# A change to a kernel

A Trainium2 kernel in raw Bass. Each change is traced through the code before it is run; then its result is given, and at the end why.

## The inputs

From the reference program:

~~~python
D_MODEL = 1024
BATCH = 1
SEQ = 256
DEPTH = 2
GRID_W = 64
D_MIX = D_MODEL
GROUP_W = D_MIX // 4
HEAD_DIM = 64
CONV_A_WIDTH = 31
GQA_HEADS = GROUP_W // HEAD_DIM
GQA_KV_HEADS = 2
CHUNK = 128
SGU_GROUPS = GROUP_W // HEAD_DIM
SGU_GROUP_DIM = GROUP_W // SGU_GROUPS
MLA_HEADS = GROUP_W // HEAD_DIM
MLA_Q_LORA = 3 * D_MODEL // 16
MLA_KV_LORA = D_MODEL // 8
MLA_NOPE = 64
MLA_ROPE = 32
MLA_V = GROUP_W // MLA_HEADS
Q_BLOCK = 128
ROPE_THETA = 10000.0
D_FF = 2816
FFN_CONV_WIDTH = 3
DEEPNORM_ALPHA = (2 * DEPTH) ** 0.25
DEEPNORM_BETA = (8 * DEPTH) ** -0.25
LN_EPS = 1e-5
RMS_EPS = 1e-6
SPLIT_SIZES = (2 * GROUP_W,
               GQA_HEADS * HEAD_DIM,
               GQA_KV_HEADS * HEAD_DIM,
               GQA_KV_HEADS * HEAD_DIM,
               2 * GROUP_W,
               MLA_Q_LORA,
               MLA_KV_LORA,
               MLA_ROPE)
D_IN_PROJ = sum(SPLIT_SIZES)
FFN_RESIDUAL = 0.5
SSD_HEADS = 16
SSD_HEAD_DIM = 64
SSD_GROUPS = 2
BLOCK = 128
def setup_inputs(seed=0):
    out = dict(first_inputs(seed))
    for name, value in second_inputs(seed + 1).items():
        if name != "x":
            out[name + "_2"] = value
    return out
def setup_inputs(seed=0):
    import zlib
    import numpy as np
    out = dict(_drawn_inputs(seed))
    spreads = {}
    factors = {'conv_a_b': 6.826,
     'ln_a_g': 8.0,
     'ln_a_b': 8.0,
     'qk_norm_q': 8.0,
     'qk_norm_k': 8.0,
     'sgu_ln_g': 8.0,
     'sgu_ln_b': 8.0,
     'sgu_b': 8.0,
     'mla_q_norm': 8.0,
     'mla_kv_norm': 8.0,
     'ffn_conv_b': 5.047,
     'mem_norm_2': 7.318,
     'mem_knorm_2': 8.0,
     'ssd_conv_b_2': 3.876,
     'attn_bqkv_2': 4.558,
     'attn_qnorm_2': 7.924,
     'attn_knorm_2': 8.0,
     'attn_sinks_2': 117.503,
     'attn_bo_2': 4.145,
     'xattn_norm_2': 8.0,
     'xattn_qnorm_2': 8.0}
    for name, (base, spread) in spreads.items():
        noise = np.random.default_rng([zlib.crc32(name.encode()), seed]).standard_normal(out[name].shape)
        drawn = base * np.exp(spread * noise) if base else spread * noise
        out[name] = __import__('jax').numpy.asarray(drawn.astype(out[name].dtype))
    for name, factor in factors.items():
        out[name] = (out[name] * factor).astype(out[name].dtype)
    return out
~~~

## The kernel

This version passes the check below. Parts that the changes do not touch are left out, as marked.

~~~python
from contextlib import ExitStack
import numpy as np
import concourse.bass as bass
from concourse import mybir
ALU = mybir.AluOpType
ACT = mybir.ActivationFunctionType
F32 = mybir.dt.float32
F32R = mybir.dt.float32r
AX_X = mybir.AxisListType.X
P = 128
T = 256
TT = T // P
D = 1024
KT = D // P
HALF = 512
# ... lines 16 to 18 left out
UNIT = 2048
RING = 3
# ... lines 21 to 31 left out
MASKED = -1e30
def constant_columns():
# ... lines 34 to 40 stand in the diff
        out[name] = (at, w)
        at += w
    return out, at
def constants():
    cols, total = constant_columns()
    c = np.zeros((P, total), np.float32)
    def put(name, a):
        at, w = cols[name]
        a = np.asarray(a, np.float32)
        c[:a.shape[0], at:at + w] = a
    def rope(head_dim, t):
# ... lines 52 to 56 left out
        cos = np.zeros((head_dim, len(t)), np.float32)
        sin = np.zeros((head_dim, len(t)), np.float32)
        rot = np.zeros((head_dim, head_dim), np.float32)
# ... lines 60 to 69 left out
    eye = np.eye(P)
# ... lines 71 to 75 left out
    cos, sin, rot = rope(64, t)
    put("rope_cos", np.tile(cos, (2, 1)))
    put("rope_sin", np.tile(sin, (2, 1)))
    rot2 = np.kron(np.eye(2), rot)
    put("rot_q", rot2.T)
    for v in range(2):
        dup = np.zeros((P, P))
        for b in range(2):
            dup[64 * b:64 * b + 64, 64 * v:64 * v + 64] = np.eye(64)
# ... lines 85 to 96 stand in the diff
    k = np.arange(2 * P)[None, :]
    dist = i + P - k
    ok = (dist >= 0) & (dist < P)
    band = np.where(ok, dist, -MASKED)
    put("band", np.concatenate([band[:, P:], band], axis=1))
    put("pool_count", np.tile(np.concatenate(
        [np.float32(1) / np.minimum(t[:POOL_PAD] + 1, w).astype(np.float32) for w in POOL_WINDOWS])[None], (P, 1)))
    put("slopes", np.tile(np.repeat([-2.0 ** (-8.0 * (h + 1) / 16) for h in range(16)], TT)[None], (P, 1)))
# ... lines 105 to 122 left out
        at = 0
# ... lines 124 to 128 left out
RAW_UNITS = {"mla0": "m0.mv", "mla1": "m1.mv", "pool": "spo3"}
IN_ORDER = (0, 1, 2, 3, 6, 7, 4, 5)
OUT_ORDER = (1, 2, 3, 0)
# ... lines 132 to 134 left out
SSD_OUT_ORDER = (4, 5, 6, 7, 0, 1, 2, 3)
# ... lines 136 to 138 left out
        out += [(f"{tag}.gate{c}", 1), (f"{tag}.up{c}", 1), (f"{tag}.down{c - 1}", 1)]
    return out + [(f"{tag}.down{NCHUNK - 1}", 1)]
# ... lines 141 to 147 stand in the diff
        units += ffn_units(f"ffn1.{l}")
        if l == 0:
            units += [(f"ssd{j}", 1) for j in SSD_ORDER] + [("pool", 1)] + [(f"ssdout{j}", 1) for j in SSD_OUT_ORDER]
        else:
            units += [(f"qkv{j}", 1) for j in QKV_ORDER] + [(f"swaout{j}", 1) for j in range(4)]
# ... lines 153 to 155 left out
    place, landed, q = {}, [0] * RING, 0
    for n, (name, dmas) in enumerate(units):
        landed[n % RING] += 16 * dmas
        raw = name in RAW_UNITS
        place[name] = (n, n % RING, landed[n % RING], None if raw else q)
# ... lines 161 to 165 left out
    def next(self, sem, k=1):
        key = id(sem)
        self.value[key] = self.value.get(key, 0) + k
        if self.turn is None:
            return self.value[key]
        assert key in self.per, "a semaphore that the loop doesn't declare"
        return self.turn * self.per[key] + self.value[key]
# ... lines 173 to 184 left out
    def claim(self, bank, name):
        self.fills[bank] += 1
        assert name not in self.of, name
        self.of[name] = (bank, self.fills[bank])
        return self.fills[bank]
def attention_heads(kind, buf, l=0):
    heads = []
# ... lines 192 to 223 left out
def mixed_block_kernel(nc, inp, consts, mem_dram, out, upto=None):
    cols, ncols = constant_columns()
    ngroups, prow = parameter_rows()
    place = weight_units()
    names = Names()
    with ExitStack() as ctx:
        def sb(name, shape, dt=F32):
            return ctx.enter_context(nc.sbuf_tensor(name, shape, dt))
        def sem(name):
            return ctx.enter_context(nc.semaphore(name))
        bank = [ctx.enter_context(nc.psum_tensor(f"bank{b}", [P, HALF], F32)) for b in range(8)]
        raw = sb("raw", [P, RING, UNIT])
# ... lines 236 to 240 left out
        act_hi = sb("act_hi", [P, 2, 2, T], F32R)
        act_lo = sb("act_lo", [P, 2, 2, T], F32R)
        mix = sb("mix", [P, 2 * KT, T])
# ... lines 244 to 247 left out
        wide = sb("wide", [P, 2, D])
        st = sb("st", [P, 64])
        eps = sb("eps", [P, 4])
        bn = sb("bn", [P, TT, 2, 6])
        mv = sb("mv", [P, TT, 2])
        sd = sb("sd", [P, TT])
        rs = sb("rs", [P, 4])
# ... lines 255 to 305 left out
        c_s = carve("mixer", TT, 256)
        sgu_wt = carve("mixer", 4, P)
        sgu_ln = carve("mixer", 2, 256)
        sgu_b = carve("mixer", 2, P, at=0)
# ... lines 310 to 320 stand in the diff
        m_dev = carve("mixer", TT)
# ... lines 322 to 370 left out
        def cst(name):
            a, w = cols[name]
            return con[:, a:a + w]
# ... lines 374 to 379 left out
        act_split = sem("act_split")
# ... lines 381 to 384 left out
        unit_passed = sem("unit_passed")
        bank_full = [sem(f"bank_full{b}") for b in range(8)]
# ... lines 387 to 395 left out
        wide_in = sem("wide_in")
        wide_used = sem("wide_used")
        x_done = sem("x_done")
        small_in = sem("small_in")
        z_ready = sem("z_ready")
        sd_ready = sem("sd_ready")
        var_ready = sem("var_ready")
        center_ready = sem("center_ready")
        silu_ready = sem("silu_ready")
        conv_ready = sem("conv_ready")
# ... lines 406 to 408 left out
        sq_ready = sem("sq_ready")
# ... lines 410 to 416 stand in the diff
        sv_ready = sem("sv_ready")
# ... lines 418 to 431 left out
        vec_step = sem("vec_step")
# ... lines 433 to 435 left out
        xlo_ready = sem("xlo_ready")
# ... lines 437 to 442 stand in the diff
        RESIDUAL |= {("xattn_norm_2", 0): ("ssd.out", 1.0), ("xattn_norm_2", 1): ("swa.out", 1.0)}
        RESIDUAL |= {("ffn2_norm_2", l): (f"xo{l}", 1.0) for l in range(2)}
        RESIDUAL |= {("ffn1_norm_2", 1): ("ffn2.0", "r"), ("store", 0): ("ffn2.1", "r")}
        RESIDUAL |= {("mix", l): (f"m{l}.out", None) for l in range(2)}
        RESIDUAL |= {("ffn", l): (f"conv{l}", None) for l in range(2)}
        AFTER = {name: key for key, (name, _) in RESIDUAL.items()}
        DEFERRED = [("ffn2_norm_2", 0), ("ffn1_norm_2", 1), ("ffn2_norm_2", 1), ("xattn_norm_2", 0), ("xattn_norm_2", 1)]
        ORDER = [(tt, h) for tt in range(TT) for h in range(2)]
# ... lines 451 to 485 left out
        SMALL_AT, at = {}, 0
# ... lines 487 to 518 left out
        def _(pe):
            seen = Count()
            mm = pe.matmul
            def claim(b, name):
                n = names.claim(b, name)
                if n >= 2:
                    pe.wait_ge(bank_drained[b], n - 1)
                return bank[b]
            def taken(name):
                b, n = names.of[name]
                pe.wait_ge(bank_drained[b], n)
# ... lines 530 to 608 left out
            NEXT_FFN = {f"mix{l}": f"conv{l}" for l in range(2)} | {"ffn1": "ffn1.0", "ffn1_norm_21": "ffn1.1"}
# ... lines 610 to 635 left out
            def finish_rows(tag, bank_done):
# ... lines 637 to 650 left out
                nxt = NEXT_FFN.get(f"{key[0]}{key[1]}")
# ... lines 652 to 665 left out
            act = (act_hi, act_lo)
            def out_banks(tag):
# ... lines 668 to 675 stand in the diff
                def rows_of(tt, h):
# ... lines 677 to 686 left out
            def out_rows(units, tag):
                out_banks(tag)
                for u in range(len(units)):
                    rows_of = out_unit(units, u)
# ... lines 691 to 730 left out
            def ffn_any(tag, prev, scaled):
# ... lines 732 to 754 left out
                def down(k, c, turns, last=False):
# ... lines 756 to 758 left out
                    def rows_of(tt, h):
# ... lines 760 to 836 left out
            def mixer(l):
# ... lines 838 to 886 left out
                def scores(p):
                    for i in range(2):
                        claim(i, f"{t}.s{p}{i}")
                    for tt in range(TT):
                        for i in range(2):
                            dst = bank[i][:, T * tt:T * tt + T]
                            if p < 2:
                                r = 64 * i
# ... lines 895 to 903 stand in the diff
                    pe.wait_ge(prob_ready, seen.next(prob_ready))
# ... lines 905 to 913 left out
                def outputs(p):
# ... lines 915 to 924 left out
                def branch_c():
# ... lines 926 to 935 left out
                def mean_a():
                    pe.wait_ge(conv_ready, seen.next(conv_ready))
                    claim(0, f"{t}.amean")
                    for j in range(2):
                        ins = mm(bank[0][:, 0:T], cst("mean256"), a_acc[:, j, :], start=j == 0, stop=j == 1)
                    ins.then_inc(bank_full[0], 1)
                def variance_a():
                    pe.wait_ge(asq_ready, seen.next(asq_ready))
                    claim(1, f"{t}.avar")
                    for j in range(2):
                        ins = mm(bank[1][:, 0:T], cst("mean256"), a_sq[:, j, :], start=j == 0, stop=j == 1)
                    ins.then_inc(bank_full[1], 1)
                pe.wait_ge(rot_ready, seen.next(rot_ready))
# ... lines 949 to 952 left out
                uq, uq2 = w[:, 0:384], w[0:64, 384:768]
                ukv, sw = w[:, 768:1280], w[:, 1280:1792]
                claim(4, f"{t}.sw")
                for g in range(4):
                    ins = first(pe.transpose(bank[4][:, P * g:P * g + P], sw[:, P * g:P * g + P], ident))
# ... lines 958 to 1021 stand in the diff
                turned("mix_norm_20")
# ... lines 1023 to 1086 left out
                def outputs(g):
# ... lines 1088 to 1195 left out
                def turn_probs(p):
                    pe.wait_ge(prob_ready, seen.next(prob_ready))
                    for e in range(2):
                        claim(2 + e, f"w.p{p}{e}")
                        for i in range(3):
                            ins = pe.transpose(bank[2 + e][:, P * i:P * i + P],
                                               w_prob[:, 2 * (p % 3) + e, P * i:P * i + P], ident)
                        ins.then_inc(bank_full[2 + e], 1)
# ... lines 1204 to 1288 left out
        def _(act):
            seen = Count()
            def step(ins):
                ins.then_inc(act_step, 1)
                act.wait_ge(act_step, seen.next(act_step))
            def full(name):
                b, n = names.of[name]
                act.wait_ge(bank_full[b], n)
                return bank[b]
            def taken(name):
                b, n = names.of[name]
                act.wait_ge(bank_drained[b], n)
            def drained(name, ins):
                ins.then_inc(bank_drained[names.of[name][0]], 1)
            def copy(dst, src):
                return act.activation(dst, src, ACT.Copy)
            split_next = [0]
            def split():
                q = split_next[0]
                split_next[0] += 1
                slot, value, begun, n = split_waits(q)
                act.wait_ge(landed[slot], value)
                if begun is not None:
                    act.wait_ge(unit_passed, begun)
                copy(w_hi[:, q % RING, 0:n], raw[:, slot, 0:n]).then_inc(hi_ready, 1)
# ... lines 1314 to 1471 left out
            def attention(heads, tag, behind={}):
                def result(h):
                    d = heads[h]
                    if d["last"]:
                        g = sum(e["last"] for e in heads[:h])
                        b = full(f"{tag}.o{g}")
                        if len(d["v"]) == 2:
                            drained(f"{tag}.o{g}", copy(mix[:, d["tile"]:d["tile"] + 2, :], b[:, :]))
                        else:
                            drained(f"{tag}.o{g}", copy(mix[:, d["tile"], :], b[:, 0:T]))
# ... lines 1482 to 1504 left out
            def mixer(l):
# ... lines 1506 to 1549 left out
                def turned_pair(p):
                    for i in range(2):
                        b = full(f"{t}.p{p}{i}")
                        drained(f"{t}.p{p}{i}", copy(prob_t[:, i, :], b[:, :]))
# ... lines 1554 to 1560 stand in the diff
                def deviation_a():
                    b = full(f"{t}.avar")
                    drained(f"{t}.avar", act.activation(a_sd[:, :], b[:, 0:T], ACT.Sqrt, bias=eps[:, 0:1]))
                def activate_a():
                    act.wait_ge(anorm_ready, seen.next(anorm_ready))
                    for j in range(2):
                        ins = act.activation(mix[:, j, :], a_acc[:, j, :], ACT.Silu,
                                             scale=par_col("ln_a_g", 2 * l + j), bias=par_col("ln_a_b", 2 * l + j))
# ... lines 1569 to 1608 stand in the diff
                    b = full(f"sp{k}")
# ... lines 1610 to 1614 left out
                    drained(f"sp{k}", ins)
                def turned_inputs(tt):
                    for h in range(2):
                        b = full(f"sxt{tt}{h}")
                        drained(f"sxt{tt}{h}", copy(s_xtok[:, tt, HALF * h:HALF * h + HALF], b[:, :]))
                def decays(hp):
                    taken(f"srow{hp}")
                    act.activation(s_seg[:, hp % 2, :], s_seg[:, hp % 2, :], ACT.Exp).then_inc(seg_exp, 1)
# ... lines 1623 to 1750 left out
                def turned_pair(p):
                    for e in range(2):
                        b = full(f"w.p{p}{e}")
                        drained(f"w.p{p}{e}", copy(w_pt[:, e, :], b[:, 0:3 * P]))
                def result(p):
                    act.wait_ge(even_rows, seen.next(even_rows))
                    b = full(f"w.o{p}")
                    drained(f"w.o{p}", copy(mix[:, p, :], b[:, 0:T]))
# ... lines 1759 to 1807 left out
        def _(dve):
            seen = Count()
            def step(ins):
                ins.then_inc(vec_step, 1)
                dve.wait_ge(vec_step, seen.next(vec_step))
            def full(name):
                b, n = names.of[name]
                dve.wait_ge(bank_full[b], n)
                return bank[b]
            def taken(name):
                b, n = names.of[name]
                dve.wait_ge(bank_drained[b], n)
            def drained(name, ins):
                ins.then_inc(bank_drained[names.of[name][0]], 1)
            def stt(out, in0, scalar, in1, op0, op1):
                return dve.scalar_tensor_tensor(out=out, in0=in0, scalar=scalar, in1=in1, op0=op0, op1=op1)
            def tt_(out, in0, in1, op):
                return dve.tensor_tensor(out=out, in0=in0, in1=in1, op=op)
            def spread(ap, n):
                return ap.unsqueeze(1).broadcast_to([ap.shape[0], n, ap.shape[1]])
            def over(ap, n):
                return ap.unsqueeze(2).broadcast_to([ap.shape[0], ap.shape[1], n])
            def two(ap):
                return ap.rearrange("p (a b) -> p a b", a=2)
            split_next = [0]
            split_late = []
            def split():
                q = split_next[0]
                split_next[0] += 1
                slot, _, _, n = split_waits(q)
                dve.wait_ge(hi_ready, q + 1)
                tt_(w_lo[:, q % RING, 0:n], raw[:, slot, 0:n], w_hi[:, q % RING, 0:n].bitcast(F32),
                    ALU.subtract).then_inc(unit_split, 1)
# ... lines 1841 to 1889 left out
            def stats_half(tt, h, src):
                dve.bn_stats(bn[:, tt, h, :], src[:, HALF * h:HALF * h + HALF]).then_inc(vec_step, 1)
                seen.next(vec_step)
            def aggregate(tt):
                dve.wait_ge(vec_step, seen.next(vec_step, 0))
                dve.bn_aggr(mv[:, tt, :], bn[:, tt, :, :]).then_inc(var_ready, 1)
            def inverse(tt):
                dve.wait_ge(sd_ready, seen.next(sd_ready))
                step(dve.reciprocal(rs[:, tt:tt + 1], sd[:, tt:tt + 1]))
            def center_scale(tt, dst, src):
                inverse(tt)
                return dve.tensor_scalar(dst, src, mv[:, tt, 0:1], rs[:, tt:tt + 1], ALU.subtract, ALU.mult)
            def head_norm(tag, h, raw, dst, gain, done):
# ... lines 1903 to 1908 left out
            def start():
# ... lines 1910 to 1940 left out
                def cols(name, l):
                    g, at, _ = prow[name]
                    return par[:, g, at + KT * l:at + KT * l + KT]
# ... lines 1944 to 2100 left out
            def attention(heads, tag, behind={}):
# ... lines 2102 to 2111 left out
                def finish(h):
                    d = heads[h]
                    taken(f"{tag}.s{h}")
                    step(dve.reciprocal(rsum[:, h % 2, :], expsum[:, h % 2, :]))
                    for t in range(TT):
                        part = prob[:, h % 2, d["at"][t]:d["at"][t] + d["keys"][t]]
                        ins = dve.tensor_scalar(part, part, rsum[:, h % 2, t:t + 1], None, ALU.mult)
                    ins.then_inc(prob_ready, 1)
                maxima(0)
                for h in range(len(heads)):
                    if h + 1 < len(heads):
                        maxima(h + 1)
                    finish(h)
                    if h in behind:
# ... lines 2126 to 2133 stand in the diff
                taken(f"{t}.a")
                g = prow[f"conv_a_w{l}"][0]
                for j in range(2):
                    dve.tensor_scalar(a_acc[:, j, :], a_pad[:, j, 0:T], par[:, g, j:j + 1],
                                      par_col("conv_a_b", 2 * l + j), ALU.mult, ALU.add).then_inc(vec_step, 1)
                done = seen.next(vec_step, 2)
                def taps(tap0, turns, done):
                    with dve.Fori(0, turns, 1) as i:
                        for k in range(2):
                            for j in range(2):
                                dve.wait_ge(vec_step, i * 4 + done - 1 + 2 * k + j)
                                stt(a_acc[:, j, :], a_pad[:, j, bass.ds(i * 2 + tap0 + k, T)],
                                    par[:, g, bass.ds(i * 4 + 2 * (tap0 + k) + j, 1)], a_acc[:, j, :],
                                    ALU.mult, ALU.add).then_inc(vec_step, 1)
# ... lines 2148 to 2150 left out
                def more_taps(tap0, turns):
                    taps(tap0, turns, seen.next(vec_step, 0))
                split()
# ... lines 2154 to 2159 stand in the diff
                step(dve.reciprocal(g_sd[:, 2, :], g_sd[:, 2, :]))
                taken(f"{t}.kv")
                stt(g_raw[:, 2, :], g_raw[:, 2, :], par_col("qk_norm_k", l), g_sd[:, 2, :],
# ... lines 2163 to 2169 stand in the diff
                b = full(f"{t}.krot")
                drained(f"{t}.krot", tt_(g_sd[:, 0:2, :], two(b[:, :]), spread(cst("rope_sin"), 2), ALU.mult))
                b = full(f"{t}.kdup")
                drained(f"{t}.kdup", tt_(g_k[:, :, :], two(b[:, :]), spread(cst("rope_cos"), 2), ALU.mult))
                taken(f"{t}.kdup")
                tt_(g_q[:, :, :], g_q[:, :, :], g_t[:, :, :], ALU.add)
                tt_(g_k[:, :, :], g_k[:, :, :], g_sd[:, 0:2, :], ALU.add).then_inc(rot_ready, 1)
# ... lines 2177 to 2193 left out
                def finish(p):
# ... lines 2195 to 2203 left out
                def value_stats():
                    taken(f"{t}.sv")
                    for tt in range(TT):
                        ins = dve.bn_stats(bn[:, tt, 0, :], c_s[:, tt, :])
                    step(ins)
# ... lines 2209 to 2234 stand in the diff
                    drained(f"{t}.c", tt_(g_t[:, :, :].rearrange("p j (n c) -> p j n c", n=TT),
                                          b[:, :].rearrange("p (j n c) -> p j n c", j=2, n=TT),
                                          sgu_b[:, :, :].unsqueeze(2).broadcast_to([P, 2, TT, P]), ALU.add))
                    taken(f"{t}.c")
                    step(tt_(mix[:, 4:6, :], g_t[:, :, :], c_u[:, :, :], ALU.mult))
                def center_a():
                    b = full(f"{t}.amean")
                    drained(f"{t}.amean", tt_(a_acc[:, :, :], a_acc[:, :, :], spread(b[:, 0:T], 2), ALU.subtract))
                def scale_a():
                    taken(f"{t}.avar")
                    step(dve.reciprocal(a_sd[:, :], a_sd[:, :]))
                    tt_(a_acc[:, :, :], a_acc[:, :, :], spread(a_sd[:, :], 2), ALU.mult).then_inc(anorm_ready, 1)
                def operand(u, *what):
                    for w in what:
                        taken(f"{t}.{w}")
                    if u >= 2:
# ... lines 2251 to 2287 stand in the diff
                for j in range(6):
# ... lines 2289 to 2302 left out
                dve.wait_ge(small_in, SMALL_AT["ssd"])
# ... lines 2304 to 2484 left out
                def operand(u):
                    for j in range(2):
                        taken(f"w.o{2 * u + j}")
                    if u >= 2:
                        dve.wait_ge(unit_passed, place[f"swaout{u - 2}"][0] + 2)
                    split_operand(u % 2, mix[:, 2 * u:2 * u + 2, :])
# ... lines 2491 to 2543 left out
        def _(pool):
            seen = Count()
            def step(ins):
                ins.then_inc(pool_step, 1)
                pool.wait_ge(pool_step, seen.next(pool_step))
            def full(name):
                b, n = names.of[name]
                pool.wait_ge(bank_full[b], n)
            def load_wide(gain, bias):
                for i, src in enumerate((gain, bias)):
                    pool.dma_start(wide[:, i, :], src.partition_broadcast(P)).then_inc(wide_in, 16)
                seen.next(wide_in, 32)
            def apply_wide(next_load, z_count, behind):
# ... lines 2557 to 2564 left out
                ins.then_inc(x_done, 1)
                pool.wait_ge(x_done, seen.next(x_done))
                pool.sem_inc(wide_used, 1)
                load_wide(*next_load)
            def start():
                pool.wait_ge(x_in, 16 * TT)
                load_wide(inp["ln_in_g"], inp["ln_in_b"])
                seen.next(z_ready, TT)
                pool.wait_ge(mem_ready, 4)
                pool.dma_start(mem_dram[0], work[:, WORK - 4096:WORK - 2048]).then_inc(mem_out, 16)
                for j in range(4):
# ... lines 2576 to 2582 stand in the diff
                    for i in range(2):
                        pool.dma_start(wide[0:16, i, :],
                                       consts[0:16, cols["pick"][0] + D * i:cols["pick"][0] + D * i + D]
                                       ).then_inc(wide_in, 16)
# ... lines 2587 to 2595 stand in the diff
                t = f"m{l}"
                full(f"{t}.a")
                pool.wait_ge(mem_out, 32)
                for i, name in enumerate(("sgu_ln_g", "sgu_ln_b")):
                    pool.dma_start(sgu_ln[:, i, :], inp[name][l].partition_broadcast(P)).then_inc(small_in, 16)
                b, n = names.of[f"{t}.a"]
                pool.wait_ge(bank_drained[b], n)
# ... lines 2603 to 2614 stand in the diff
                    pool.dma_start(s_head[:, i, :], inp[name][0].partition_broadcast(P)).then_inc(small_in, 16)
# ... lines 2616 to 2618 left out
                def skip():
                    pool.wait_ge(small_in, SMALL_AT["ssd"])
# ... lines 2621 to 2663 left out
        def _(sp):
# ... lines 2665 to 2688 left out
            def start():
                sp.dma_start(memx[:, :, :], inp["mem_2"][0].rearrange("(t p) d -> p t d", p=P)).then_inc(memx_in, 16)
                sp.wait_ge(stage_clear, 1)
                for dst, src in stage_loads(True):
                    sp.dma_start(dst, src).then_inc(early_in, 16)
                late, sent = stage_loads(False), 0
                for j in range(8):
                    columns(f"mem{j}", inp["mem_wkv_2"], 256 * j, 256)
                    if j == 2:
                        for tt in range(TT):
                            sp.dma_start(x[:, tt, :], inp["x"][0, P * tt:P * tt + P, :]).then_inc(x_in, 16)
                    if j >= 2:
                        upto_row = STAGE_DMAS * (j - 1) // 6
                        for dst, src in late[sent:upto_row]:
                            sp.dma_start(dst, src).then_inc(stage_in, 16)
                        sent = upto_row
            def mixer(l):
                w = inp["w_in"][l]
                for j in IN_ORDER:
# ... lines 2708 to 2716 stand in the diff
                    rows(f"out{l}.{j}", inp["w_out"][l], 2 * P * j)
            def stream_ffn(tag, w_up, w_down):
                up = w_up.rearrange("(k p) n -> p k n", p=P)
                down = w_down.rearrange("(r p) n -> p r n", p=P)
                _, s0, _, q0 = place[f"{tag}.gate0"]
                columns(f"{tag}.gate0", w_up, 0, 256)
                columns(f"{tag}.up0", w_up, DFF, 256)
                def load(k, i, dst_rows, src):
                    s = (s0 + k) % RING
                    sp.wait_ge(unit_split, q0 + k - RING + 1 if i is None else i * 6 + q0 + k - RING + 1)
                    sp.dma_start(raw[:, s, :].rearrange("p (a b) -> p a b", a=dst_rows), src).then_inc(landed[s], 16)
# ... lines 2728 to 2736 left out
            def ffn(kind, l):
# ... lines 2738 to 2782 left out
    inp = {n: nc.dram_tensor(f"in_{n}", arrays[f"in_{n}"].shape, F32, kind="ExternalInput").ap() for n in INPUTS}
# ... lines 2784 to 2796 left out
~~~

## The check

Each version is built for the chip and then run in the instruction-level simulator with its race detector on. The run must end, and the outputs must be finite and agree with the reference within bounds. A version can fail by a data race, a semaphore race, a deadlock, NaN or inf, wrong values, a read of memory that it has not written, or a refusal by the build. The simulator fills memory that was never written with NaN and refuses most reads of bytes that still belong to an earlier tile.

## Change 1, to the kernel above

~~~diff
--- before.py
+++ after.py
@@ -34,7 +34,7 @@
     widths = [("ident", 128), ("ones", 128), ("mean256", 128), ("mean64", 128),
               ("rope_cos", 256), ("rope_sin", 256), ("rot_q", 128),
               ("dup0", 128), ("dup1", 128), ("rotdup0", 128), ("rotdup1", 128),
-              ("mla_cos", 256), ("mla_sin", 256), ("mla_rot", 96),
+              ("mla_cos", 256), ("mla_sin", 256), ("mla_rot", 128), ("mla_dup", 128), ("mla_rotdup", 128),
               ("upto", 128), ("after_mask", 128), ("band", 384), ("pool_count", 64), ("slopes", 32), ("pick", 2048)]
     at, out = 0, {}
     for name, w in widths:
@@ -85,12 +85,12 @@
         put(f"dup{v}", dup.T)
         put(f"rotdup{v}", (dup @ rot2).T)
     cos, sin, rot = rope(32, t)
-    at, w = cols["mla_cos"]
-    c[64:96, at:at + w] = cos
-    at, w = cols["mla_sin"]
-    c[64:96, at:at + w] = sin
-    at, w = cols["mla_rot"]
-    c[64:96, at + 64:at + 96] = rot.T
+    put("mla_cos", np.tile(cos, (4, 1)))
+    put("mla_sin", np.tile(sin, (4, 1)))
+    put("mla_rot", np.kron(np.eye(4), rot.T))
+    for name, a in (("mla_dup", np.eye(32)), ("mla_rotdup", rot.T)):
+        at, w = cols[name]
+        c[64:96, at:at + w] = np.tile(a, (1, 4))
     i, j = np.arange(P)[:, None], np.arange(P)[None, :]
     put("upto", i <= j)
     put("after_mask", np.where(i <= j, 0.0, MASKED))
@@ -141,7 +141,7 @@
 def weight_units():
     units = [(f"mem{j}", 1) for j in range(8)]
     for l in range(2):
-        units += [(f"in{l}.{j}", 1) for j in IN_ORDER] + [(f"mla{l}", 4)]
+        units += [(f"in{l}.{j}", 1) for j in IN_ORDER] + [(f"mla{l}", 9)]
         units += [(f"out{l}.{j}", 1) for j in OUT_ORDER]
         units += ffn_units(f"conv{l}")
     for l in range(2):
@@ -310,11 +310,13 @@
         m_c = carve("mixer", 3, T)
         m_sd = carve("mixer", 2, T)
         m_sq = g_sq
-        m_q = carve("mixer", 4, T, at=512)
-        m_k = carve("mixer", 4, T, at=1536)
+        m_qn = carve("mixer", 2, T, at=512)
+        m_kn = carve("mixer", 2, T, at=1024)
+        m_r = carve("mixer", 2, T, at=1536)
         m_v = carve("mixer", TT, 256, at=2560)
         m_kr = carve("mixer", T)
-        m_t = carve("mixer", 2, HALF, at=3072)
+        m_t = carve("mixer", 2, T, at=3072)
+        m_qr = carve("mixer", T, at=3584)
         pair_prob = (prob, g_prob)
         g_dev = carve("mixer", 4, TT)
         g_qs = carve("mixer", 4, TT)
@@ -410,7 +412,7 @@
         headsd_ready = sem("headsd_ready")
         norm_ready = sem("norm_ready")
         rot_ready = sem("rot_ready")
-        svn_ready = sem("svn_ready")
+        rounded = sem("rounded")
         max_ready = sem("max_ready")
         exp_ready = sem("exp_ready")
         prob_ready = sem("prob_ready")
@@ -437,6 +439,7 @@
         row_ready = sem("row_ready")
         qsum_ready = sem("qsum_ready")
         even_rows = sem("even_rows")
+        turned_ready = sem("turned_ready")
         gain_ready = sem("gain_ready")
         zgate_ready = sem("zgate_ready")
         RESIDUAL = {("mix_norm_2", l): (f"ffn1.{l}", "r") for l in range(2)}
@@ -668,8 +671,12 @@
                 for tt in range(TT):
                     for h in range(2):
                         claim(4 + 2 * tt + h, f"{tag}.{tt}{h}")
-            def out_unit(units, u):
-                pe.wait_ge(act_split, seen.next(act_split))
+            def out_unit(units, u, halves=None):
+                if halves is None:
+                    pe.wait_ge(act_split, seen.next(act_split))
+                else:
+                    for name in halves:
+                        taken(name)
                 w = weights(units[u], (2, D))
                 first = First()
                 end = u == len(units) - 1
@@ -895,9 +902,17 @@
                                 ins = mm(dst, g_q[r:r + 64, p, P * tt:P * tt + P], g_k[r:r + 64, p, :],
                                          start=True, stop=True)
                             else:
-                                h = 2 * (p - 2) + i
-                                ins = mm(dst, m_q[0:96, h, P * tt:P * tt + P], m_k[0:96, h, :],
-                                         start=True, stop=True)
+                                r = 64 * i
+                                mm(dst, m_qn[r:r + 64, p - 2, P * tt:P * tt + P], m_kn[r:r + 64, p - 2, :],
+                                   start=True, stop=False)
+                            if p < 2 and tt == TT - 1:
+                                ins.then_inc(bank_full[i], 1)
+                        if p < 2:
+                            continue
+                        for i in range(2):
+                            r = 64 * i + 32 * (p - 2)
+                            ins = mm(bank[i][:, T * tt:T * tt + T], m_r[r:r + 32, 0, P * tt:P * tt + P],
+                                     m_r[r:r + 32, 1, :], start=False, stop=True)
                             if tt == TT - 1:
                                 ins.then_inc(bank_full[i], 1)
                 def turn_probs(p):
@@ -958,64 +973,61 @@
                 ins.then_inc(bank_full[4], 1)
                 scores(1)
                 taken(f"{t}.cq")
+                def up_project(dst, cols):
+                    mm(dst, cols(uq), m_c[:, 0, :], start=True, stop=False)
+                    return mm(dst, cols(uq2), m_c[0:64, 1, :], start=False, stop=True)
+                claim(5, f"{t}.mr")
+                mm(bank[5][:, T:2 * T], cst("mla_dup")[64:96, :], m_kr[64:96, :], start=True, stop=True)
+                up_project(bank[5][:, 0:T], lambda w: w[:, 256:384]).then_inc(bank_full[5], 1)
+                claim(6, f"{t}.mrr")
+                mm(bank[6][:, T:2 * T], cst("mla_rotdup")[64:96, :], m_kr[64:96, :], start=True, stop=True)
+                turn_probs(0)
+                claim(7, f"{t}.mq")
                 for hp in range(2):
-                    b = 5 + hp
-                    claim(b, f"{t}.mq{hp}")
-                    for j in range(2):
-                        h = 2 * hp + j
-                        mm(bank[b][0:96, T * j:T * j + T], uq[:, 96 * h:96 * h + 96], m_c[:, 0, :],
-                           start=True, stop=False)
-                        ins = mm(bank[b][0:96, T * j:T * j + T], uq2[:, 96 * h:96 * h + 96], m_c[0:64, 1, :],
-                                 start=False, stop=True)
-                    ins.then_inc(bank_full[b], 1)
+                    ins = up_project(bank[7][:, T * hp:T * hp + T],
+                                     lambda w: w[:, P * hp:P * hp + P])
+                ins.then_inc(bank_full[7], 1)
+                pe.wait_ge(turned_ready, seen.next(turned_ready))
+                mm(bank[6][:, 0:T], cst("mla_rot"), m_qr, start=True, stop=True).then_inc(bank_full[6], 1)
                 pe.wait_ge(latent_ready, seen.next(latent_ready))
+                claim(4, f"{t}.mk")
                 for hp in range(2):
-                    b = (7, 4)[hp]
-                    claim(b, f"{t}.mk{hp}")
-                    for j in range(2):
-                        h = 2 * hp + j
-                        ins = mm(bank[b][0:64, T * j:T * j + T], ukv[:, P * h:P * h + 64], m_c[:, 2, :],
-                                 start=True, stop=True)
-                    ins.then_inc(bank_full[b], 1)
-                claim(5, f"{t}.mv")
+                    ins = mm(bank[4][:, T * hp:T * hp + T], ukv[:, P * hp:P * hp + P], m_c[:, 2, :],
+                             start=True, stop=True)
+                ins.then_inc(bank_full[4], 1)
+                outputs(0)
+                claim(3, f"{t}.mv")
                 for tt in range(TT):
-                    ins = mm(bank[5][:, 256 * tt:256 * tt + 256], m_c[:, 2, P * tt:P * tt + P],
-                             ukv.rearrange("p (h c) -> p h c", h=4)[:, :, 64:128], start=True, stop=True)
-                ins.then_inc(bank_full[5], 1)
-                turn_probs(0)
-                rot = cst("mla_rot")[64:96, :]
-                for hp in range(2):
-                    taken(f"{t}.mq{hp}")
-                    claim(6 + hp, f"{t}.mqr{hp}")
-                    mm(bank[6 + hp][0:96, :], rot, m_q[64:96, 2 * hp:2 * hp + 2, :], start=True,
-                       stop=True).then_inc(bank_full[6 + hp], 1)
-                claim(4, f"{t}.mkr")
-                mm(bank[4][0:96, 0:T], rot, m_kr[64:96, :], start=True, stop=True).then_inc(bank_full[4], 1)
-                outputs(0)
+                    ins = mm(bank[3][:, 256 * tt:256 * tt + 256], m_c[:, 2, P * tt:P * tt + P],
+                             ukv[:, 256:512], start=True, stop=True)
+                ins.then_inc(bank_full[3], 1)
                 turn_probs(1)
-                branch_c()
-                outputs(1)
-                units = [f"out{l}.{j}" for j in OUT_ORDER]
-                def out_rows_of(u):
-                    rows_of = out_unit(units, u)
-                    for tt, h in ORDER:
-                        rows_of(tt, h)
-                taken(f"{t}.mv")
+                taken(f"{t}.mk")
                 pe.wait_ge(rot_ready, seen.next(rot_ready))
                 scores(2)
+                outputs(1)
+                branch_c()
+                units = [f"out{l}.{j}" for j in OUT_ORDER]
                 out_banks(f"{t}.out")
-                out_rows_of(0)
+                rows_of = out_unit(units, 0, (f"{t}.o0", f"{t}.o1"))
+                rows_of(0, 0)
+                rows_of(0, 1)
                 scores(3)
-                out_rows_of(1)
+                rows_of(1, 0)
+                rows_of(1, 1)
                 turn_probs(2)
+                rows_of = out_unit(units, 1)
+                rows_of(0, 0)
+                rows_of(0, 1)
                 outputs(2)
                 turn_probs(3)
+                mean_a()
+                rows_of(1, 0)
                 outputs(3)
-                mean_a()
-                rows_of = out_unit(units, 2)
+                variance_a()
+                rows_of(1, 1)
+                rows_of = out_unit(units, 2, (f"{t}.o2", f"{t}.o3"))
                 for tt, h in ORDER:
-                    if (tt, h) == (1, 0):
-                        variance_a()
                     rows_of(tt, h)
                 finish_rows(f"{t}.out", out_unit(units, 3))
             def ssd():
@@ -1554,7 +1566,9 @@
                 def result(p):
                     act.wait_ge(even_rows, seen.next(even_rows))
                     b = full(f"{t}.o{p}")
-                    drained(f"{t}.o{p}", copy(mix[:, 2 + p if p < 2 else 4 + p, :], b[:, 0:T]))
+                    if p == 2:
+                        act.wait_ge(unit_passed, place[f"out{l}.{OUT_ORDER[0]}"][0] + 2)
+                    copy(act_hi[:, 0, p % 2, :], b[:, 0:T]).then_inc(rounded, 1)
                 def squares_a():
                     taken(f"{t}.amean")
                     act.activation(a_sq[:, :, :], a_acc[:, :, :], ACT.Square).then_inc(asq_ready, 1)
@@ -1569,40 +1583,40 @@
                     ins.then_inc(branch_a, 1)
                 exponentials(0)
                 split()
+                b = full(f"{t}.sv")
+                drained(f"{t}.sv", act.activation(c_s[:, :, :], b[:, :], ACT.Gelu_apprx_tanh))
                 b = full(f"{t}.u")
                 drained(f"{t}.u", act.activation(c_u[:, :, :], b[:, :], ACT.Gelu_apprx_tanh))
-                b = full(f"{t}.sv")
-                drained(f"{t}.sv", act.activation(c_s[:, :, :], b[:, :], ACT.Gelu_apprx_tanh))
                 b = full(f"{t}.sw")
                 drained(f"{t}.sw", copy(sgu_wt[:, :, :], b[:, :]))
+                b = full(f"{t}.mr")
+                copy(m_qr, b[:, 0:T]).then_inc(turned_ready, 1)
+                turned_pair(0)
                 act.wait_ge(var_ready, seen.next(var_ready))
                 act.activation(sd[:, 0:TT], mv[:, :, 1], ACT.Sqrt, bias=eps[:, 0:1]).then_inc(sd_ready, 1)
                 exponentials(1)
-                for hp in range(2):
-                    b = full(f"{t}.mq{hp}")
-                    drained(f"{t}.mq{hp}", copy(m_q[0:96, 2 * hp:2 * hp + 2, :], b[0:96, :]))
-                for hp in range(2):
-                    b = full(f"{t}.mk{hp}")
-                    drained(f"{t}.mk{hp}", copy(m_k[0:64, 2 * hp:2 * hp + 2, :], b[0:64, :]))
+                result(0)
+                b = full(f"{t}.mq")
+                drained(f"{t}.mq", copy(m_qn[:, :, :], b[:, :]))
+                b = full(f"{t}.mk")
+                drained(f"{t}.mk", copy(m_kn[:, :, :], b[:, :]))
                 b = full(f"{t}.mv")
                 drained(f"{t}.mv", copy(m_v[:, :, :], b[:, :]))
-                turned_pair(0)
-                split()
-                result(0)
                 turned_pair(1)
+                split()
                 result(1)
                 exponentials(2)
-                split()
                 exponentials(3)
-                split()
                 turned_pair(2)
+                split()
+                split()
                 result(2)
                 turned_pair(3)
+                squares_a()
                 result(3)
-                squares_a()
                 deviation_a()
-                split()
                 activate_a()
+                split()
                 split()
             def ssd():
                 def pool_input(k):
@@ -2126,8 +2140,14 @@
                         behind[h]()
             def mixer(l):
                 t = f"m{l}"
-                split()
-                split()
+                def gain_rows(tt):
+                    step(tt_(x[:, tt, :], z[:, tt, :], wide[:, 0, :], ALU.mult))
+                def bias_rows(tt):
+                    return tt_(x[:, tt, :], x[:, tt, :], wide[:, 1, :], ALU.add)
+                split()
+                split()
+                dve.wait_ge(wide_in, 32 * (1 + 2 * l))
+                gain_rows(0)
                 taken(f"{t}.ag")
                 b = full(f"{t}.a")
                 drained(f"{t}.a", tt_(a_pad[:, :, PAD_A:PAD_A + T], two(b[:, :]), two(gate_a[:, :]), ALU.mult))
@@ -2154,6 +2174,7 @@
                 taps(1, 2, done)
                 split()
                 more_taps(5, 3)
+                more_taps(11, 3)
                 split()
                 dve.wait_ge(mem_out, 32)
                 taken(f"{t}.kms")
@@ -2163,7 +2184,7 @@
                     ALU.mult, ALU.mult).then_inc(norm_ready, 1)
                 dve.wait_ge(norm_ready, seen.next(norm_ready))
                 split()
-                more_taps(11, 1)
+                more_taps(17, 1)
                 b = full(f"{t}.qrot")
                 drained(f"{t}.qrot", tt_(g_t[:, :, :], two(b[:, :]), spread(cst("rope_sin"), 2), ALU.mult))
                 tt_(g_q[:, :, :], g_raw[:, 0:2, :], spread(cst("rope_cos"), 2), ALU.mult)
@@ -2209,26 +2230,28 @@
                     for tt in range(TT):
                         ins = dve.bn_aggr(mv[:, tt, :], bn[:, tt, 0, :])
                     ins.then_inc(var_ready, 1)
+                    dve.wait_ge(var_ready, seen.next(var_ready))
+                    dve.wait_ge(small_in, SMALL_AT[t])
+                    for tt in range(TT):
+                        step(stt(c_s[:, tt, :], c_s[:, tt, :], mv[:, tt, 0:1], sgu_ln[:, 0, :], ALU.subtract, ALU.mult))
                 def value_norm():
                     dve.wait_ge(sd_ready, seen.next(sd_ready))
                     step(dve.reciprocal(rs[:, 0:TT], sd[:, 0:TT]))
                     for tt in range(TT):
-                        ins = dve.tensor_scalar(c_s[:, tt, :], c_s[:, tt, :], mv[:, tt, 0:1], rs[:, tt:tt + 1],
-                                                ALU.subtract, ALU.mult)
-                    ins.then_inc(svn_ready, 1)
+                        ins = stt(c_s[:, tt, :], c_s[:, tt, :], rs[:, tt:tt + 1], sgu_ln[:, 1, :], ALU.mult, ALU.add)
+                    ins.then_inc(sv_ready, 1)
                 def latent_rope():
-                    for hp in range(2):
-                        b = full(f"{t}.mqr{hp}")
-                        drained(f"{t}.mqr{hp}", tt_(two(m_t[64:96, hp, :]), two(b[64:96, :]),
-                                                    spread(cst("mla_sin")[64:96, :], 2), ALU.mult))
-                    tt_(m_q[64:96, :, :], m_q[64:96, :, :], spread(cst("mla_cos")[64:96, :], 4), ALU.mult)
-                    b = full(f"{t}.mkr")
-                    drained(f"{t}.mkr", tt_(m_sd[64:96, 0, :], b[64:96, 0:T], cst("mla_sin")[64:96, :], ALU.mult))
-                    step(tt_(m_kr[64:96, :], m_kr[64:96, :], cst("mla_cos")[64:96, :], ALU.mult))
-                    tt_(m_q[64:96, :, :], m_q[64:96, :, :],
-                        m_t[64:96, :, :].rearrange("p a (b c) -> p (a b) c", b=2), ALU.add)
-                    tt_(m_k[64:96, :, :], spread(m_kr[64:96, :], 4), spread(m_sd[64:96, 0, :], 4),
-                        ALU.add).then_inc(rot_ready, 1)
+                    b = full(f"{t}.mrr")
+                    drained(f"{t}.mrr", tt_(m_t[:, :, :], two(b[:, :]), spread(cst("mla_sin"), 2), ALU.mult))
+                    b = full(f"{t}.mr")
+                    drained(f"{t}.mr", tt_(m_r[:, :, :], two(b[:, :]), spread(cst("mla_cos"), 2), ALU.mult))
+                    taken(f"{t}.mr")
+                    taken(f"{t}.mrr")
+                    tt_(m_r[:, :, :], m_r[:, :, :], m_t[:, :, :], ALU.add).then_inc(rot_ready, 1)
+                def low_half(p):
+                    dve.wait_ge(rounded, seen.next(rounded))
+                    drained(f"{t}.o{p}", tt_(act_lo[:, 0, p % 2, :], bank[2][:, 0:T],
+                                             act_hi[:, 0, p % 2, :].bitcast(F32), ALU.subtract))
                 def gate_c():
                     b = full(f"{t}.c")
                     dve.wait_ge(small_in, SMALL_AT[t])
@@ -2251,37 +2274,41 @@
                         dve.wait_ge(unit_passed, place[f"out{l}.{OUT_ORDER[u - 2]}"][0] + 2)
                     k = 2 * OUT_ORDER[u]
                     split_operand(u % 2, mix[:, k:k + 2, :])
-                more_taps(13, 1)
+                more_taps(19, 1)
                 maxima(0)
-                more_taps(15, 2)
+                more_taps(21, 1)
+                finish(0)
                 split()
                 value_stats()
                 maxima(1)
-                finish(0)
                 value_norm()
-                more_taps(19, 1)
+                latent_rope()
+                low_half(0)
                 finish(1)
-                more_taps(21, 2)
-                latent_rope()
-                operand(0, "o0", "o1")
+                more_taps(23, 2)
                 maxima(2)
+                low_half(1)
                 gate_c()
                 operand(1, "c")
                 split()
                 finish(2)
-                more_taps(25, 1)
+                more_taps(27, 1)
                 maxima(3)
-                split()
+                more_taps(29, 1)
+                dve.memset(st[:, 34:35], 0.0).then_inc(conv_ready, 1)
                 finish(3)
-                more_taps(27, 2)
-                dve.memset(st[:, 34:35], 0.0).then_inc(conv_ready, 1)
-                split()
-                operand(2, "o2", "o3")
+                split()
+                low_half(2)
                 center_a()
                 split()
+                low_half(3)
+                step(bias_rows(0))
                 scale_a()
+                gain_rows(1)
                 dve.wait_ge(branch_a, l + 1)
                 operand(3)
+                bias_rows(1).then_inc(x_done, 1)
+                split()
                 split_late.append(True)
             def ssd():
                 split()
@@ -2576,7 +2603,7 @@
                     b, n = names.of[f"memv{j}"]
                     pool.wait_ge(bank_drained[b], n)
                 pool.dma_start(mem_dram[1], work[:, WORK - 2048:WORK]).then_inc(mem_out, 16)
-                apply_wide((inp["ln_mix_g"][0], inp["ln_mix_b"][0]), TT, f"in0.{IN_ORDER[2]}")
+                seen.next(z_ready, TT)
             def norm(tag, l):
                 if (tag, l) == ("ffn", 1):
                     pool.wait_ge(wide_used, 4 + TT)
@@ -2587,9 +2614,11 @@
                     seen.next(wide_in, 32)
                     seen.next(z_ready, 3)
                 elif tag in ("mix", "ffn"):
-                    nxt = {("mix", 0): ("ffn", 0), ("ffn", 0): ("mix", 1), ("mix", 1): ("ffn", 1)}[tag, l]
-                    apply_wide((inp[f"ln_{nxt[0]}_g"][nxt[1]], inp[f"ln_{nxt[0]}_b"][nxt[1]]), 3,
-                               f"conv{l}.gate1" if tag == "mix" else f"in1.{IN_ORDER[2]}")
+                    if tag == "ffn":
+                        seen.next(z_ready, 3)
+                        return
+                    nxt = ("ffn", l)
+                    apply_wide((inp[f"ln_{nxt[0]}_g"][nxt[1]], inp[f"ln_{nxt[0]}_b"][nxt[1]]), 3, f"conv{l}.gate1")
                 elif tag == "mix_norm_2":
                     seen.next(z_ready, 3)
             def mixer(l):
@@ -2603,12 +2632,9 @@
                 for i in range(2):
                     pool.dma_start(sgu_b[64 * i:64 * i + 64, :, :],
                                    inp["sgu_b"][l, i:4:2, :].partition_broadcast(64)).then_inc(small_in, 16)
-                pool.wait_ge(small_in, SMALL_AT[t])
-                pool.wait_ge(svn_ready, seen.next(svn_ready))
-                def both(i):
-                    return sgu_ln[:, i, :].unsqueeze(1).broadcast_to([P, TT, 256])
-                step(pool.tensor_tensor(out=c_s[:, :, :], in0=c_s[:, :, :], in1=both(0), op=ALU.mult))
-                pool.tensor_tensor(out=c_s[:, :, :], in0=c_s[:, :, :], in1=both(1), op=ALU.add).then_inc(sv_ready, 1)
+                pool.wait_ge(x_done, seen.next(x_done))
+                pool.sem_inc(wide_used, 1)
+                load_wide(inp["ln_mix_g"][l], inp["ln_mix_b"][l])
             def ssd():
                 full("sx0")
                 for i, name in enumerate(("ssd_dt_bias_2", "ssd_a_log_2", "ssd_d_2")):
@@ -2708,9 +2734,17 @@
                     columns(f"in{l}.{j}", w, *((1728, 160) if j == 7 else (256 * j, 256)))
                 name = f"mla{l}"
                 s, k = turn_for(name), place[name][1]
-                sp.dma_start(raw[:, k, 0:384], inp["mla_w_uq"][l, 0:P, :]).then_inc(s, 16)
-                sp.dma_start(raw[0:64, k, 384:768], inp["mla_w_uq"][l, P:192, :]).then_inc(s, 16)
-                sp.dma_start(raw[:, k, 768:1280], inp["mla_w_ukv"][l]).then_inc(s, 16)
+                def heads(w):
+                    return w.rearrange("p (h c) -> p h c", h=4)
+                for rows_at, m, at in ((0, P, 0), (P, 64, 384)):
+                    uq = inp["mla_w_uq"][l, rows_at:rows_at + m, :]
+                    sp.dma_start(heads(raw[0:m, k, at:at + 256]), heads(uq)[:, :, 0:64]).then_inc(s, 16)
+                    for i in range(2):
+                        sp.dma_start(raw[0:m, k, at + 256 + 64 * i:at + 320 + 64 * i].rearrange("p (b c) -> p b c", b=2),
+                                     heads(uq)[:, i:4:2, 64:96]).then_inc(s, 16)
+                for j in range(2):
+                    sp.dma_start(heads(raw[:, k, 768 + 256 * j:1024 + 256 * j]),
+                                 heads(inp["mla_w_ukv"][l])[:, :, 64 * j:64 * j + 64]).then_inc(s, 16)
                 sp.dma_start(raw[:, k, 1280:1792].rearrange("p (g q) -> p g q", g=4),
                              inp["sgu_w"][l].rearrange("g p q -> p g q")).then_inc(s, 16)
                 for j in OUT_ORDER:
~~~

### Trace

1. Hunks in order.
- Constants: `mla_rot` 96 to 128 columns, new `mla_dup`, `mla_rotdup`; cos and sin on all 128 partitions.
- `weight_units`: mla unit 4 to 9 DMAs.
- Carves: `m_qn`, `m_kn`, `m_r`, `m_qr` replace `m_q`, `m_k`; `m_t` shrinks.
- Semaphores: `svn_ready` gone, `rounded` and `turned_ready` new.
- PE: `out_unit(halves)`, split nope/rope scores, new order over banks 2 to 7.
- ACT: `result` writes `act_hi`; drains reordered.
- DVE: gain and bias rows on `x`, sgu norm in `value_stats`/`value_norm`, new `latent_rope`, `low_half`, taps moved.
- Pool: one `apply_wide` per layer removed, `load_wide` after `x_done`, sgu multiply-add removed.
- SP: mla loads split by head.

2. DMA count. For each of two row ranges, one nope DMA and two rope DMAs make 6. Two ukv DMAs and one sgu DMA give 9, matching `(f"mla{l}", 9)`.

3. Do the head layouts agree? Rope columns `256+64*i` take heads `i:4:2`, so partition `64*i+32*b` starts head `i+2*b`. `scores(p)` uses `r = 64*i + 32*(p-2)`, so b = p-2 and the head is 2(p-2)+i. Nope uses `m_qn[64*i.., p-2]`, the same head. `mla_dup` repeats the 32 key rows four times, and `kron(eye(4), rot.T)` rotates each block. The values agree.

4. PSUM flags in `scores(2)`. For tt=0, bank 0 gets start=True on columns 0:256, bank 1 likewise, then both add with start=False before tt=1 clears bits. At tt=1 the tt=0 sums are complete. Can different row tiles write one bank at once? Within one p each bank sees one row tile per size: bank 0 rows 0-63 and then rows 0-31 (p=2) or 32-63 (p=3), bank 1 rows 64-127 and then rows 64-95 or 96-127; between p=2 and p=3 stands `claim`'s wait. The start partitions 0/32/64/96 are legal. Banks 5 and 6 hold separate finished groups on disjoint columns, so a later first-matmul clear costs nothing.

5. Bank 5 has two readers: ACT `copy(m_qr, b[:, 0:T])` and DVE in `latent_rope`. DVE first does `full(mrr)`. That increment comes from a PE matmul issued after `turned_ready`, itself ACT's completion. The reads are ordered. Bank 6 increments full only on its second matmul, after both column halves are written.

6. `rounded`: ACT copies `o{p}` into `act_hi[:, 0, p%2]`, then DVE waits `rounded` and drains the bank. For p=2, ACT waits until the unit after the first out unit has begun, and PE begins that unit before `outputs(2)`. PE takes `o0,o1` and later `o2,o3`; `act_split` is awaited only for units 1 and 3, matching `operand(1)` and `operand(3)`. Which bank `outputs` claims is left out; DVE assumes bank 2.

7. `wide` and `x_done`. Layer 0 waits 32 (ln_in). Pool then loads mix0 (64), and `apply_wide` loads ffn0 (96). Layer 1 waits 32*3 = 96. After that mix1 is 128 and ffn1 160. `wide_used` reaches 4 from mixer0, mix0, mixer1, mix1, as the `4 + TT` wait needs. `bias_rows(1).then_inc(x_done, 1)` follows the last read of `wide`, and Pool reloads only after it.

8. Taps: 1-4, 5-10, 11-16, 17-18, 19-20, 21-22, 23-26, 27-28, 29-30, all covered once. ACT splits are six before and after; DVE splits are five before and after. Does the order deadlock? DVE reaches `low_half(2)` after `finish(3)` and a split; ACT's two splits after `turned_pair(2)` can need the second out unit begun, and PE begins it straight after `turn_probs(2)`. From DVE PE needs only work that is already issued, `finish(2)` and `operand(1)` among it. No cycle appears on the printed lines.

9. The sgu norm moves onto DVE. The lines, of which the wait and the `stt` are new, are:
`ins = dve.bn_aggr(mv[:, tt, :], bn[:, tt, 0, :])`, `ins.then_inc(var_ready, 1)`,
`dve.wait_ge(var_ready, seen.next(var_ready))`, then
`stt(c_s[:, tt, :], c_s[:, tt, :], mv[:, tt, 0:1], sgu_ln[:, 0, :], ...)`.
Does this wait really name the new increment? `seen` is DVE's own `Count`. Outside a loop `next` returns only what DVE has counted so far plus 1.

10. Other increments of `var_ready` come from DVE's `aggregate(tt)`: `dve.bn_aggr(...).then_inc(var_ready, 1)`. That function does not call `seen.next(var_ready)`. Contrast `stats_half`, which increments `vec_step` and then counts it with `seen.next(vec_step)`. The layer norms that feed `center_scale` go through `sd_ready` in `inverse`, so DVE had no need to count `var_ready`. The diff adds no count.

11. Numbers for l=0. The two row tiles of x have been aggregated before `z` exists, so `var_ready` is at least 2 before the mixer. If nothing else is counted, `seen.next(var_ready)` returns 1 in layer 0 and 2 in layer 1. Both are met long before this `bn_aggr` completes. The wait passes at once.

12. Does another wait cover it? `dve.wait_ge(small_in, SMALL_AT[t])` counts Pool's DMAs, which wait on bank `a` and `mem_out`, not on `mv`. The `step` before `bn_aggr` covers only `bn`. ACT's `sd_ready` would cover `mv`, but it is awaited only later, in `value_norm`. So the [P,1] scalar `mv[:, 0, 0:1]` is read right behind its writer. The Trainium skill on VectorE says exactly this, a per-partition scalar taken from the preceding op without a semaphore, is read stale, and that the DRAIN does not make it safe. Some DVE callers of `aggregate` are left out, so counting there cannot be excluded.

13. Remaining places. `value_norm` reads `c_s` after stepped writes and stepped `rs`; that is ordered. `m_kr` is now read by PE after `taken(cq)` but before `latent_ready`; its writer is left out, so that stays open. `latent_rope` waits for both drains before the add. The matmul, DMA and VectorE operands have legal starts and memories.

14. Weighing. Values, layout, `wide` counts and slot order hold. The fault met first is the stale `var_ready` threshold: an unordered write and read of `mv` on DVE, on every schedule, unless an unprinted line advances that count. The early `m_kr` read is a second possible race. The forecast is a data race on `mv` in `value_stats` of layer 0.

Verdict before the run: it fails with a data race (chance of passing: 32 in 100).

### Result

The version failed with a data race.

~~~text
RaceCondition: Single-core race (core 0)
READ(mv) without proper synchronization with prior op WRITE(mv) which is DVE instruction #139, but this READ is only synchronized with DVE instructions through #138.
Prior Instruction I-9746 : DVE BNStatsAggregate wait:S[vec_step]>=69 out=[dt.float32@mv_set:[[4, 128], [1, 2]]] in=[dt.float32@bn_set:[[24, 128], [1, 6]]] 
Current Instruction I-9750 : DVE TensorScalarPtr wait:S[small_in]>=64 out=[dt.float32@work_set+11836:[[15104, 128], [1, 256]]] in=[dt.float32@work_set+11836:[[15104, 128], [1, 256]], dt.float32@mv_set:[[4, 128], [1, 1]], dt.float32@work_set+12860:[[15104, 128], [1, 256]]] op0=AluOpType.subtract reverse0=False op1=AluOpType.mult reverse1=False apply_transpose=False is_tensor_scalar_addr=False is_scalar_tensor_tensor=True is_tensor_tensor_scan=False negate_second_output=False  update:S[vec_step]++1
~~~

## Trying a fix

Steps 9 to 12 found it: instruction #139 is the `bn_aggr` into `mv[:, 0, :]`, I-9750 the first `stt` reading it. Coverage stops at #138. The repair counts the last aggregate on `vec_step` and lets the last `stt` raise `var_ready` for ACT.

~~~diff
--- before.py
+++ after.py
@@ -2230,9 +2230,9 @@
                     for tt in range(TT):
                         ins = dve.bn_aggr(mv[:, tt, :], bn[:, tt, 0, :])
-                    ins.then_inc(var_ready, 1)
-                    dve.wait_ge(var_ready, seen.next(var_ready))
+                    step(ins)
                     dve.wait_ge(small_in, SMALL_AT[t])
                     for tt in range(TT):
-                        step(stt(c_s[:, tt, :], c_s[:, tt, :], mv[:, tt, 0:1], sgu_ln[:, 0, :], ALU.subtract, ALU.mult))
+                        ins = stt(c_s[:, tt, :], c_s[:, tt, :], mv[:, tt, 0:1], sgu_ln[:, 0, :], ALU.subtract, ALU.mult)
+                    ins.then_inc(var_ready, 1)
                 def value_norm():
                     dve.wait_ge(sd_ready, seen.next(sd_ready))
~~~

`step(ins)` waits for both aggregates. ACT still gets one `var_ready` increment, and `sd_ready` orders the `c_s` writes before `value_norm`. ACT now also waits on `small_in`, but Pool's loads need nothing later from ACT, so no cycle appears. The early `m_kr` read by PE and later reordered buffers remain possible hidden faults, since their left-out writers cannot be checked. Chance of passing: 70 in 100.

The patched version passed the check.

The run confirms that waiting on `vec_step` after the last `bn_aggr` removes the race; the patched version was not run on a chip. The patch cures the fault and keeps the sgu norm on DVE. It gives up an overlap: ACT's Sqrt of the variance now waits for both `stt` passes and their `small_in` loads, more than `mv` needs. `aggregate` still leaves `var_ready` uncounted on DVE, so a later DVE wait built from that count would be short again.

## Why change 1 failed

A wait orders only those increments without which its value cannot be reached. Here the new wait's value could be reached without the increment of this `bn_aggr`, so the wait did not order the read of `mv`. In the passing kernel DVE first read the mixer's `mv` in `value_norm`, behind `sd_ready`, which ACT raises after waiting for `var_ready`.

Harm on a chip is unclear and not run. The Trainium skill's VectorE page measured stale scalars directly behind their writer, but says one intervening DVE op removes the effect. Here `bn_aggr` for tt = 1 stands between the reported pair. The page also reports that AWS's compiler treats a same-engine read-after-write as needing a semaphore.

The trace in hindsight. The forecast was right. Steps 9 to 11 decided it by comparing `aggregate` with `stats_half` and finding the uncounted `var_ready`.

Step 12 is false at "read right behind its writer" and "says exactly this": `bn_aggr` for tt = 1 stands between the write of `mv[:, 0, :]` and its read, the case in which the page reports no stale value.

Step 11's "at least 2" and step 12's reserve about callers rested on left-out lines. The message settles that the threshold was too low to order the read. Step 8's reason for ACT's splits, and its "only" for what PE needs, also rested on left-out lines. Its five DVE splits are those of the last `mixer` hunk alone; six more stand unchanged in the printed lines.

The second possible fault, the early `m_kr` read of step 13, stands unchanged in the patched version, so the checker accepts it. Its writer is not printed, so the line that orders it cannot be named; the printed `taken(f"{t}.cq")` may be that line.

To carry over. When a change adds a wait whose threshold comes from `seen.next` on a semaphore that is also incremented elsewhere, check that each earlier increment, by whichever engine, was also counted in the waiting engine's own `Count`. Otherwise the computed threshold can already be met, and the wait need not order the increment it was written for.
